# A change to a kernel

A Trainium2 kernel in raw Bass. Each change is traced through the code before it is run; then its result is given, and at the end why.

## The inputs

From the reference program:

~~~python
D_MODEL = 1024
BATCH = 1
SEQ = 512
DEPTH = 1
CHUNK = 64
N_META = 16
Q_BLOCK = 128
HEAD_DIM = 64
H_SB = 8
H_DIFF = 4
D_SB = H_SB * HEAD_DIM
D_DIFF = H_DIFF * 2 * HEAD_DIM
D_MIX = D_SB + D_DIFF
D_IN = 3 * D_SB + 3 * D_DIFF
N_BUCKETS = 32
MAX_DISTANCE = 128
N_EXPERTS = 32
TOP_K = 4
D_FF = D_MODEL
SWIGLU_ALPHA = 1.702
SWIGLU_LIMIT = 7.0
EXPERT_BLOCK = 128
NORM_EPS = 1e-6
SUBLN_EPS = 1e-5
NEG_BIG = -1e30
kernel_name = "hymba_stickbreak_diffattn_gptoss_moe"
_drawn_inputs = setup_inputs
def setup_inputs(seed: int = 0) -> dict:
    key = jax.random.key(seed)
    ks = jax.random.split(key, 20)
    f32 = jnp.float32
    nrm = lambda k, shape, s: jax.random.normal(k, shape, f32) * s
    return {
        "x": nrm(ks[0], (BATCH, SEQ, D_MODEL), 1.0),
        "meta_tokens": nrm(ks[1], (N_META, D_MODEL), 1.0),
        "rel_bias": nrm(ks[2], (N_BUCKETS, H_DIFF), 0.3),
        "attn_norm": 1.0 + nrm(ks[3], (DEPTH, D_MODEL), 0.02),
        "w_in": nrm(ks[4], (DEPTH, D_MODEL, D_IN), D_MODEL ** -0.5),
        "w_out": nrm(ks[5], (DEPTH, D_MIX, D_MODEL), D_MIX ** -0.5),
        "lambda_q1": nrm(ks[6], (DEPTH, HEAD_DIM), 0.1),
        "lambda_k1": nrm(ks[7], (DEPTH, HEAD_DIM), 0.1),
        "lambda_q2": nrm(ks[8], (DEPTH, HEAD_DIM), 0.1),
        "lambda_k2": nrm(ks[9], (DEPTH, HEAD_DIM), 0.1),
        "subln_gain": 1.0 + nrm(ks[10], (DEPTH, 2 * HEAD_DIM), 0.02),
        "ffn_norm": 1.0 + nrm(ks[11], (DEPTH, D_MODEL), 0.02),
        "w_router": nrm(ks[12], (DEPTH, D_MODEL, N_EXPERTS), D_MODEL ** -0.5),
        "b_router": nrm(ks[13], (DEPTH, N_EXPERTS), 0.01),
        "w1": nrm(ks[14], (DEPTH, N_EXPERTS, D_MODEL, 2 * D_FF), D_MODEL ** -0.5),
        "b1": nrm(ks[15], (DEPTH, N_EXPERTS, 2 * D_FF), 0.01),
        "w2": nrm(ks[16], (DEPTH, N_EXPERTS, D_FF, D_MODEL), D_FF ** -0.5),
        "b2": nrm(ks[17], (DEPTH, N_EXPERTS, D_MODEL), 0.01),
        "final_norm": 1.0 + nrm(ks[18], (D_MODEL,), 0.02),
    }
def setup_inputs(seed=0):
    import zlib
    import numpy as np
    out = dict(_drawn_inputs(seed))
    spreads = {}
    factors = {'lambda_k2': 4.229, 'b1': 8.0, 'b2': 8.0, 'final_norm': 2.905}
    for name, (base, spread) in spreads.items():
        noise = np.random.default_rng([zlib.crc32(name.encode()), seed]).standard_normal(out[name].shape)
        drawn = base * np.exp(spread * noise) if base else spread * noise
        out[name] = __import__('jax').numpy.asarray(drawn.astype(out[name].dtype))
    for name, factor in factors.items():
        out[name] = (out[name] * factor).astype(out[name].dtype)
    return out
~~~

## The kernel

This version passes the check below. Parts that the changes do not touch are left out, as marked.

~~~python
import numpy as np
import concourse.bass as bass
from concourse import mybir
from contextlib import ExitStack
F32 = mybir.dt.float32
BF16 = mybir.dt.bfloat16
I32 = mybir.dt.int32
U32 = mybir.dt.uint32
ACT = mybir.ActivationFunctionType
ALU = mybir.AluOpType
AX = mybir.AxisListType
P = 128
D = 1024
KT = D // P
T = 512
TT = T // P
META = 16
NKEY = META + T
HD = 64
HS, HF = 8, 4
NE, TOPK = 32, 4
SLOTS = 32
Q = P // SLOTS
QD = D // Q
THR = T // SLOTS
AHEAD = 64
MAXBLK = (T * TOPK + NE * (SLOTS - 1)) // SLOTS
NG = MAXBLK + 7
CH = 8192
# ... lines 30 to 55 left out
def shape_constants():
# ... lines 57 to 72 left out
    a[:, C_D] = np.arange(P) // SLOTS - spare
    a[:, C_B] = spare
    b = np.zeros((P, NCB), np.float32)
# ... lines 76 to 78 left out
    for t in range(TT):
        b[:, B_TOK + 3 * t] = np.arange(P)
        b[:, B_TOK + 3 * t + 1] = t
        b[:, B_TOK + 3 * t + 2] = 1.0
    hot = np.zeros((NE, NREL), np.float32)
# ... lines 84 to 88 left out
        self.eng, self.sem, self.n = eng, sem, 0
# ... lines 90 to 93 left out
def build(nc, I, out):
    ctx = ExitStack()
    with ctx:
        def sb(name, shape, dt=F32):
            return ctx.enter_context(nc.sbuf_tensor("sb_" + name, shape, dt))
        def sem(name):
            return ctx.enter_context(nc.semaphore(name))
        btab = nc.dram_tensor("btab", [HF, P, NREL], F32, kind="Internal")
        xfd = nc.dram_tensor("xfd", [Q * T + P, QD], F32, kind="Internal").ap()
        acc = nc.dram_tensor("accd", [Q * (T + SLOTS), QD], F32, kind="Internal").ap()
        def token_tile(table, t):
            return table[Q * P * t:Q * P * (t + 1), :].rearrange("(p c) n -> p (c n)", c=Q)
        arena = sb("arena", [P, 6 * CH])
        def slot(i):
            return arena[:, i * CH:(i + 1) * CH].rearrange("p (h k n) -> p h k n", h=2, k=KT)
        def w1t(par):
            return arena[:, 3 * par * CH:(3 * par + 2) * CH].rearrange("p (k n) -> p k n", k=KT)
        def w2t(par):
            return arena[:, (3 * par + 2) * CH:(3 * par + 3) * CH].rearrange("p (k n) -> p k n", k=KT)
        stick = arena[:, 0:CH]
# ... lines 114 to 119 left out
        dif = arena[:, CH:2 * CH]
# ... lines 121 to 127 left out
        ofs += HF * TT * P
        nmd, rsd, rid = (dif[:, ofs + i * 16:ofs + (i + 1) * 16].rearrange("p (b s) -> p b s", b=4)
                         for i in range(3))
        ofs += 48
        ssd, rinvd, nxd, nyd = (dif[:, ofs + i * HF * TT:ofs + (i + 1) * HF * TT] for i in range(4))
        ofs += 4 * HF * TT
        losc = dif[:, ofs:ofs + 2 * HF * META]
        ofs += 2 * HF * META
# ... lines 136 to 142 stand in the diff
        qs = arena[:, o:o + 4 * T].rearrange("p (f q) -> p f q", f=4)
        o += 4 * T
        qd = arena[:, o:o + 4 * T].rearrange("p (f q) -> p f q", f=4)
        o += 4 * T
        zmask = [arena[:, o + i * ZW:o + (i + 1) * ZW] for i in range(2)]
        assert o + 2 * ZW <= 4 * CH
        rrow = arena[:, 4 * CH - NKEY:4 * CH]
        assert o + 2 * ZW + NKEY <= 4 * CH
        res = arena[:, 4 * CH - TT * D:4 * CH].rearrange("p (t d) -> p t d", t=TT)
        o = 4 * CH
        h = arena[:, o:o + TT * D].rearrange("p (t d) -> p t d", t=TT)
        kT = arena[:, o:o + KT * NKEY].rearrange("p (f n) -> p f n", f=KT)
        o += KT * NKEY
        nT = arena[:, o:o + KT * NKEY].rearrange("p (k n) -> p k n", k=KT)
        mixT = arena[:, o:o + HF * T].rearrange("p (k n) -> p k n", k=HF)
        cstage = arena[:, o:o + NCB]
        o += KT * NKEY
        vreg = arena[:, o:o + 5 * D]
        v = vreg.rearrange("p (t d) -> p t d", t=5)
        o += 5 * D
        bias = arena[:, o:o + HF * NKEY].rearrange("p (h c) -> p h c", h=HF)
        bchunk = arena[0:NE, o:o + D]
        mid = arena[0:NE, o + D:o + D + D // 2].bitcast(BF16)
        o += HF * NKEY
        left = arena[:, o:6 * CH]
        gain = vreg[:, 0:D]
        turnd = vreg[:, 2 * D:2 * D + 5 * P].rearrange("p (i n) -> p i n", i=5)
        stage = [vreg[:, D:2 * D], vreg[:, 2 * D:3 * D]]
        stT = [vreg[:, (3 + i) * D:(4 + i) * D].rearrange("p (k n) -> p k n", k=KT) for i in range(2)]
        mx = vreg[0:META, 3 * D:4 * D]
# ... lines 173 to 177 left out
        route = arena[:, o - HF * NKEY:o]
        lg, gr, e32, oh = (route[:, i * P:(i + 1) * P] for i in range(4))
        lg, gr, e32 = (a.rearrange("p (t e) -> p t e", t=TT) for a in (lg, gr, e32))
        oh = oh.rearrange("p (k e) -> p k e", k=TOPK)
# ... lines 182 to 184 left out
        def turned(o):
            return work[:, o:o + QD].rearrange("p (k s) -> p k s", k=KT)
        xg = [work[:, 0:QD], work[:, QD:2 * QD]]
        xT = turned(2 * QD)
        gat = [work[:, 3 * QD:4 * QD], work[:, 4 * QD:5 * QD]]
        actT = turned(5 * QD)
        yb = [work[:, (6 + b) * QD:(7 + b) * QD] for b in range(2)]
# ... lines 192 to 197 left out
        assert o >= 3 * QD
# ... lines 199 to 236 left out
        sidx = sb("sidx", [P, NG], I32)
        etab = sb("etab", [1, NG], I32)
        btabi = sb("btabi", [1, NE], I32)
# ... lines 240 to 244 left out
        sm = sb("sm", [P, 50])
        ss, rs, rinv = sm[:, 0:5], sm[:, 5:13], sm[:, 13:18]
        gcol, nlam, lsum = sm[:, 22:23], sm[:, 23:24], sm[:, 24:26]
        nm, nx, ny, eps6, eps5 = sm[:, 29:33], sm[:, 33:34], sm[:, 34:35], sm[:, 35:36], sm[:, 38:39]
        ones1 = sm[:, 39:40]
        nx5, ny5 = sm[:, 40:45], sm[:, 45:50]
        PS = ctx.enter_context(nc.psum_tensor("PS", [P, 8, 512], F32))
        PF = PS[:, :, :].rearrange("p b n -> p (b n)")
        ca_in, cb_in, gain_in, meta_in = sem("ca_in"), sem("cb_in"), sem("gain_in"), sem("meta_in")
        x_in = [sem(f"x_in{t}") for t in range(TT)]
# ... lines 255 to 284 left out
        gather_turn, scatter_turn, idx_kept = sem("gather_turn"), sem("scatter_turn"), sem("idx_kept")
        added = sem("added")
# ... lines 287 to 290 left out
        w2_full = [[sem(f"w2_full{par}{c}") for c in range(2)] for par in range(2)]
        slots_ready, list_done, list_step, list_ready = (sem("slots_ready"), sem("list_done"),
                                                         sem("list_step"), sem("list_ready"))
        xg_in = [sem("xg_in0"), sem("xg_in1")]
        xT_ready, sel_ready = sem("xT_ready"), sem("sel_ready")
        up_done, y_done = sem("up_done"), sem("y_done")
        w1_read, w2_read = sem("w1_read"), sem("w2_read")
        gat_ready, sig_ready, hid_step, act_ready = sem("gat_ready"), sem("sig_ready"), sem("hid_step"), sem("act_ready")
# ... lines 299 to 304 stand in the diff
        EARLY = 8
        banks = [(2 * (u % 4), 2 * (u % 4) + 1) if g == 1 else (2 * (u % 4),)
                 for u, (g, _) in enumerate(units[:EARLY])]
        banks += [(3,), (4,), (5,), (3,), (4,)]
        banks += [(5,), (3, 4), (5,), (3,), (4, 5), (3,)] * 2 + [(4,)]
        PSTEPS = KT * (len(units) - EARLY)
        def evicted(u):
# ... lines 312 to 322 left out
        def w1v(e, c):
            return I["w1"][e, c * QD:(c + 1) * QD, :].rearrange("(p j) n -> p j n", j=2)
        def w2v(e, c):
            return I["w2"][e, 2 * c * QD:2 * (c + 1) * QD, :].rearrange("(p j) n -> p j n", j=4)
        def w2d(par, c):
            return w2t(par)[:, 4 * c:4 * c + 4, :]
        def quarters(row):
            return row.rearrange("p (c q m) -> p q c m", c=Q, q=Q)
        def quartered(row):
            return row.rearrange("p (q c m) -> p q c m", c=Q, q=Q)
        @block.sync
        def _(sp):
            sp.dma_start(mx, I["meta_tokens"]).then_inc(meta_in, 16)
            for t in range(TT):
                sp.dma_start(h[:, t, :], I["x"][t * P:(t + 1) * P, :]).then_inc(x_in[t], 16)
            sp.dma_start(acol[:, :], I["attn_cols"]).then_inc(gain_in, 16)
            def w_in_load(g):
                sp.dma_start(slot(g // 2)[:, g % 2], I["w_in"][:, g * 512:(g + 1) * 512]
                             .rearrange("(k p) n -> p k n", p=P)).then_inc(w_in_full[g], 16)
            w_in_load(0)
            sp.dma_start(gcol, I["subln_gain"].rearrange("a p -> p a")).then_inc(lam_in, 16)
            for j, n in enumerate(("lambda_q1", "lambda_k1", "lambda_q2", "lambda_k2")):
                sp.dma_start(lamv[:, j, :], I[n].to_broadcast([P, HD])).then_inc(lam_in, 16)
# ... lines 346 to 351 left out
            sp.dma_start(bias, bass.AP(btab, REL0 - META - (T - P), [[NREL - 1, P], [P * NREL, HF], [1, NKEY]]))\
                .then_inc(bias_in, 16)
            def wo_load(n):
                sp.dma_start(wo[:, n], I["w_out"][:, n * 512:(n + 1) * 512]
# ... lines 356 to 362 left out
            for t in range(TT):
                sp.dma_start(res[:, t, :], I["x"][t * P:(t + 1) * P, :]).then_inc(x_in[t], 16)
# ... lines 365 to 368 left out
            sp.dma_start(wr, I["w_router"].rearrange("(k p) e -> p k e", p=P)).then_inc(rout_in, 16)
            sp.dma_start(br, I["b_router"].to_broadcast([P, NE])).then_inc(rout_in, 16)
            sp.dma_start(fcol, I["ffn_cols"]).then_inc(rout_in, 16)
            sp.wait_ge(o_done, HF * TT)
            sp.dma_start(gain, I["ffn_row"].to_broadcast([P, D])).then_inc(gain_in, 16)
# ... lines 374 to 380 left out
            for t in range(TT):
# ... lines 382 to 386 left out
                else:
                    sp.wait_ge(op_done, 2 * TT)
                    sp.dma_start(w2d(0, 0), w2v(0, 0)).then_inc(w2_full[0][0], 16)
                    sp.wait_ge(xf_last, Q)
                sp.dma_start(token_tile(xfd, t),
                             stage[t % 2]).then_inc(xf_out[t], 16)
            sp.dma_start(acc[Q * T:Q * T + P, :], res[:, 0, 0:QD]).then_inc(h_out, 16)
            sp.dma_start(xfd[Q * T:Q * T + P, :], stage[1][:, 0:QD]).then_inc(xf_out[TT - 1], 16)
# ... lines 395 to 404 left out
            with sp.Fori(1, NE // 2) as i:
                for par in range(2):
                    e = sp.value_load(order[0:1, bass.ds(2 * i + par, 1)], min_val=0, max_val=NE - 1)
                    last = sp.value_load(btabi[0:1, bass.ds(2 * i + (par - 2), 1)], min_val=1, max_val=MAXBLK)
                    for c in range(4):
                        sp.wait_ge(w1_read, 4 * last + c)
                        sp.dma_start(w1t(par)[:, 2 * c:2 * c + 2, :],
                                     I["w1"][bass.ds(e, 1), c * QD:(c + 1) * QD, :]
                                     .rearrange("e (p j) n -> p (e j) n", j=2)).then_inc(w1_full[par][c], 16)
                    for c in range(2):
                        sp.wait_ge(w2_read if c == 0 else y_done, last)
# ... lines 416 to 425 stand in the diff
                sp.wait_ge(fin_odd if t % 2 else fin_ready, t // 2 + 1)
                sp.dma_start(out[t * P:(t + 1) * P, :], fg[:, t, :]).then_inc(out_out, 16)
            sp.wait_ge(out_out, 16 * TT)
        @block.gpsimd
        def _(pool):
            step = Steps(pool, pool_step)
            pool.dma_start(cstage, I["cb"]).then_inc(cb_in, 16)
            zero = Steps(pool, zeros_ready)
            zero(nc.gpsimd.memset(arena[:, 3 * CH + 8 * T:3 * CH + 8 * T + 2 * ZW], 0.0))
# ... lines 435 to 441 left out
            for c in range(3):
                src = I["b1"][:, c * D:(c + 1) * D] if c < 2 else I["b2"]
                pool.dma_start(bchunk, src).then_inc(bch_in, 16)
                pool.wait_ge(bch_in, 16 * (c + 1))
                cols = slice(c * D, (c + 1) * D)
# ... lines 447 to 452 left out
            nc.gpsimd.memset(ones1, 1.0).then_inc(ball_ready, 1)
# ... lines 454 to 483 left out
                nc.gpsimd.tensor_tensor(part[2], row, part[1], ALU.subtract).then_inc(late_gates, 1)
            def gather(n, b):
                if not (isinstance(n, int) and n == 0):
                    pool.wait_ge(gather_turn, n)
                pool.wait_ge(list_ready, n + 1)
                nc.gpsimd.tensor_tensor(sm[:, 36:37], ones1, ones1, ALU.mult).then_inc(gather_turn, 1)
                pool.indirect_dma_start(out=xg[b], out_offset=None, in_=xfd, in_offset=bass.IndirectOffsetOnAxis(
# ... lines 491 to 507 stand in the diff
            pool.wait_ge(h_out, 16 * (TT + 1))
            nc.gpsimd.tensor_tensor(sm[:, 37:38], ones1, ones1, ALU.mult).then_inc(scatter_turn, 1)
            nc.gpsimd.tensor_tensor(sm[:, 21:22], ones1, ones1, ALU.mult).then_inc(added, 2)
# ... lines 511 to 530 stand in the diff
            def rsqrt(src, y, n, eps):
                rows = slice(0, src.shape[0])
                step(nc.scalar.activation(y, src, ACT.Ln, scale=1.0 / n, bias=eps[rows]))
                act.activation(y, y, ACT.Exp, scale=-0.5).then_inc(rinv_ready, 1)
            act.preload_act_table_set("natural_log_exp_and_others")
            act.dma_start(ca[:, :], I["ca"]).then_inc(ca_in, 16)
            act.dma_start(ct, I["ct"]).then_inc(ca_in, 16)
            act.dma_start(hot, I["hot"]).then_inc(hot_in, 16)
            act.dma_start(rs[0:NE, 0:HF], I["rel_bias"]).then_inc(hot_in, 16)
            srcs = [mx] + [h[:, t, :] for t in range(TT)]
            act.wait_ge(eps_ready, 3)
            for i in range(5):
                rows = META if i == 0 else P
                act.wait_ge(meta_in if i == 0 else x_in[i - 1], 16)
# ... lines 545 to 547 left out
                act.activation(vreg[0:rows, part * D:(part + 1) * D], srcs[i], ACT.Square,
                               accum_out=ss[0:rows, i:i + 1]).then_inc(ss_done, 1)
            act.wait_ge(ss_done, 5)
            rsqrt(ss, rinv, D, eps6)
            act.wait_ge(root_first, 1)
            for i in range(5):
                rows = META if i == 0 else P
                act.activation(turnd[0:rows, i, 0:rows], ident[0:rows, 0:rows], ACT.Copy,
                               scale=rinv[0:rows, i:i + 1]).then_inc(diag_ready, 1)
            act.wait_ge(rrow_done, 1)
            act.activation(rrow[:, META:NKEY], PS[:, 1, :], ACT.Copy).then_inc(rrow_ready, 1)
            act.activation(rrow[:, 0:META], PS[:, 3, 0:META], ACT.Copy).then_inc(rrow_ready, 1)
            def value_copies(u0, u1):
                for u in range(u0, u1):
# ... lines 562 to 566 left out
                    act.activation(v[:, f, c0:c0 + 512], PS[:, banks[u][0], :], ACT.Copy, scale=rinv[:, f + 1:f + 2])\
# ... lines 568 to 570 left out
            def stick_gates(r, out, scale, ready):
                out2 = out.rearrange("p (s n) -> p s n", s=2)
                act.activation(out2[:, :, 0:512], PS[:, 0:2, :], ACT.Sigmoid, scale=scale).then_inc(ready, 1)
                act.activation(out2[:, :, 512:HW], PS[:, 2, 0:2 * (HW - 512)].rearrange("p (s n) -> p s n", s=2),
                               ACT.Sigmoid, scale=scale).then_inc(ready, 1)
# ... lines 576 to 590 left out
            for r in range(ROUNDS):
# ... lines 592 to 597 left out
                act.activation(wTx[:, 0:4, :], turned(5 * r), ACT.Copy).then_inc(wa_ready, 1)
# ... lines 599 to 603 left out
                act.activation(wTx[:, 4:6, :], turned(5 * r + 1)[:, 0:2, :], ACT.Copy).then_inc(wa_ready, 1)
# ... lines 605 to 610 left out
                act.activation(wTm[0:META, :, :], turned(5 * r + 3)[0:META, :, :], ACT.Copy).then_inc(wa_ready, 1)
                act.wait_ge(pv_done, r + 1)
                low, high = sorted(HALVES[r % 2])
                act.activation(qs[:, r // 2, :].rearrange("p (t q) -> p t q", q=P)[:, low:high + 1:high - low, :],
                               turned(5 * r + 4)[:, 0:2, :], ACT.Copy).then_inc(stick_ready, 1)
            value_copies(done, len(units))
            def diff_exp(i):
                w = META + P * (i % TT + 1)
                act.wait_ge(sc_ready, 2 * i + 2)
                for s in range(2):
                    sc = scb[i % 4][:, s, 0:w]
                    act.activation(sc, sc, ACT.Exp, scale=-1.0, bias=nmd[:, i % 4, s:s + 1],
                                   accum_out=rsd[:, i % 4, s:s + 1]).then_inc(p_ready, 1)
            def diff_copies(i):
                t = i % TT
                act.wait_ge(aT_done, i + 1)
                act.activation(aTb[i % 2][:, 0:t + 1, :],
                               PS[:, 4, 0:(t + 1) * P].rearrange("p (b q) -> p b q", q=P),
                               ACT.Copy).then_inc(aTx_ready, 1)
            def diff_squares(i):
# ... lines 631 to 633 left out
                act.activation(osq, oall[:, i, :], ACT.Square,
                               accum_out=ssd[:, i:i + 1]).then_inc(osq_done, 1)
            act.wait_ge(lo_done, 2)
            act.activation(losc, PS[:, 5, 0:2 * HF * META], ACT.Copy).then_inc(lo_ready, 1)
# ... lines 638 to 645 left out
            rsqrt(ssd, rinvd, 2 * HD, eps5)
            def token_root(t):
# ... lines 648 to 650 left out
                act.activation(stage[t % 2], res[:, t, :], ACT.Square, accum_out=ss[:, t:t + 1])\
                    .then_inc(hsq_done, 1)
                act.wait_ge(hsq_done, t + 1)
                rsqrt(ss[:, t:t + 1], rinv[:, t:t + 1], D, eps6)
            def token_scale(t):
                act.wait_ge(root_ready, t + 1)
                act.activation(quartered(stage[t % 2]), quarters(res[:, t, :]), ACT.Copy, scale=rinv[:, t:t + 1])\
                    .then_inc(scaled, 1)
            def token_copy(t):
# ... lines 660 to 662 left out
                act.activation(stT[t % 2].rearrange("p (b k) n -> p b k n", b=2),
                               PS[:, 4:6, :].rearrange("p b (k n) -> p b k n", k=4),
                               ACT.Copy).then_inc(xfT_ready, 1)
            def choice_exp(t):
                act.wait_ge(e4_in, t + 1)
                if t >= 2:
                    step(act.activation(e4, v8[:, t, 0:TOPK], ACT.Exp, bias=ntop[:, t:t + 1],
                                        accum_out=tot[:, t:t + 1]))
# ... lines 671 to 685 left out
            def sigmoid(n, b):
                act.wait_ge(gat_ready, n + 1)
                act.activation(PS[:, 2 + b, 0:QD], gat[b], ACT.Sigmoid, scale=HID_ALPHA).then_inc(sig_ready, 1)
            act.wait_ge(tab_ready, 1)
            nb = act.value_load(btabi[0:1, NE - 1:NE], min_val=1, max_val=MAXBLK)
            sigmoid(0, 0)
            with act.Fori(0, (MAXBLK + 1) // 2) as i:
                for b in range(2):
                    g = 2 * i + b
                    with act.If(g < nb):
                        act.preload_act_table(ACT.Sigmoid)
                        with act.If(g + 1 < nb):
                            sigmoid(g + 1, 1 - b)
# ... lines 699 to 714 stand in the diff
            nc.vector.memset(eps6, 1e-6).then_inc(eps_ready, 1)
# ... lines 716 to 721 stand in the diff
                step(nc.vector.tensor_scalar(nx[rows], src, 1.0 / n, eps, ALU.mult, ALU.add))
                step(nc.vector.tensor_scalar(ny[rows], y, y, nx[rows], ALU.mult, ALU.mult))
                step(nc.vector.tensor_scalar(ny[rows], ny[rows], -0.5, 1.5, ALU.mult, ALU.add))
                step(nc.vector.tensor_tensor(y, y, ny[rows], ALU.mult))
            def rsqrt_units(src, y, nx, ny, n, eps, ready, count):
                dve.wait_ge(ready, count)
                step(nc.vector.tensor_scalar(nx, src, 1.0 / n, eps, ALU.mult, ALU.add))
                step(nc.vector.tensor_tensor(ny, y, y, ALU.mult))
                step(nc.vector.tensor_tensor(ny, ny, nx, ALU.mult))
                step(nc.vector.tensor_scalar(ny, ny, -0.5, 1.5, ALU.mult, ALU.add))
# ... lines 732 to 743 left out
            for n, i in enumerate((1, 2, 3, 4, 0)):
                dve.wait_ge(tr_done, n + 1)
                s = 2 * (i % 4) if i else 2
                rows, c0 = (P, META + (i - 1) * P) if i else (META, 0)
                for b in range(2):
                    nc.vector.tensor_tensor(nT[:, 4 * b:4 * b + 4, c0:c0 + rows],
                                            PS[:, s + b, :].rearrange("p (k n) -> p k n", k=4)[:, :, 0:rows],
                                            acol[:, 4 * b:4 * b + 4].unsqueeze(2).to_broadcast([P, 4, rows]),
                                            ALU.mult).then_inc(nT_ready, 1)
            rsqrt_units(ss, rinv, nx5, ny5, D, 1e-6, rinv_ready, 1)
            nc.vector.memset(sm[:, 20:21], 0.0).then_inc(root_first, 1)
            def kept_copies(u0, u1):
                for u in range(u0, u1):
# ... lines 757 to 772 left out
                    else:
# ... lines 774 to 779 left out
                        nc.vector.tensor_scalar(part, part, rinv[0:META, 0:1], None, ALU.mult).then_inc(qk_ready, 1)
# ... lines 781 to 817 left out
            def scores(i):
# ... lines 819 to 828 left out
                if lo:
                    if hh == 0:
                        dve.wait_ge(lo_ready, 1)
                    for s in range(2):
                        nc.vector.tensor_tensor_reduce(
                            scb[c][:, s, 0:lo], losc[:, (s * HF + hh) * META:(s * HF + hh + 1) * META], bt[:, 0:lo],
                            1.0, FAR,
                            ALU.add, ALU.min, nmd[:, c, 2 + s:3 + s]).then_inc(dve_step, 1)
                        step.n += 1
                    dve.wait_ge(dve_step, step.n)
                for s in range(2):
                    nc.vector.tensor_tensor_reduce(
                        scb[c][:, s, lo:w], PS[:, n + s, 0:w - lo], bt[:, lo:w], 1.0,
                        nmd[:, c, 2 + s:3 + s] if lo else FAR,
                        ALU.add, ALU.min, nmd[:, c, s:s + 1]).then_inc(sc_ready, 1)
# ... lines 844 to 863 left out
            def half_rows(m):
                t, n = m % TT, m // TT
                dve.wait_ge(half_done, m + 1)
                dve.wait_ge(x_in[t], 32)
                part = res[:, t, n * 512:(n + 1) * 512]
                nc.vector.tensor_tensor(part, PS[:, 5, :], part, ALU.add).then_inc(half_kept, 1)
# ... lines 870 to 895 left out
            def token_rows(u):
                t, n = u // 2, u % 2
                dve.wait_ge(op_done, u + 1)
                nc.vector.tensor_tensor(res[:, t, n * 512:(n + 1) * 512], PS[:, u % 4, :],
                                        res[:, t, n * 512:(n + 1) * 512], ALU.add).then_inc(h_ready, 1)
# ... lines 901 to 908 left out
            def choose(t):
# ... lines 910 to 913 left out
                nc.vector.scalar_tensor_tensor(row, PS[:, 6 + t % 2, 0:NE], rinv[:, t:t + 1], br,
                                               ALU.mult, ALU.add).then_inc(lg_read, 1)
# ... lines 916 to 924 left out
            def weigh(t):
                row, part = e32[:, t, :], [g6[:, t, :, i] for i in range(3)]
                dve.wait_ge(e4_ready, t + 1)
                step(nc.vector.scalar_tensor_tensor(row, row, 1.0, gr[:, t, :], ALU.mult, ALU.mult,
                                                    accum_out=tot[:, t:t + 1]))
# ... lines 930 to 980 left out
            step(nc.vector.scalar_tensor_tensor(junk, PS[0:NE, 7, 0:NE], code, onesf, ALU.is_lt, ALU.mult,
                                                accum_out=rank))
            step(nc.vector.scalar_tensor_tensor(junk, ie0, rank, ct[0:NE, T_PL:T_PL + NE], ALU.is_equal, ALU.mult,
                                                accum_out=place))
# ... lines 985 to 993 left out
            def slot_list(n):
                e = dve.value_load(etab[0:1, n:n + 1] if isinstance(n, int) else etab[0:1, bass.ds(n, 1)],
                                   min_val=0, max_val=NE - 1)
                dve.wait_ge(list_done, n)
                slot_places(e, b64[:, bass.ds(n, 1)])
            def slot_rows(n, b, r):
                if not (isinstance(r, int) and r == 0):
                    dve.wait_ge(xg_in[b], r * 16)
                dve.wait_ge(list_done, n + 1)
                nc.vector.tensor_copy(c6[:, 0:6], PS[:, 5, 0:6]).then_inc(list_step, 1)
                dve.wait_ge(list_step, 4 * n + 1)
                nc.vector.tensor_scalar(c6[:, 6:7], c6[:, 4:5], float(P), c6[:, 3:4], ALU.mult, ALU.add)\
                    .then_inc(list_step, 1)
                nc.vector.tensor_scalar(c6[:, 7:8], c6[:, 5:6], ca[:, C_D:C_D + 1], ca[:, C_B:C_B + 1],
                                        ALU.mult, ALU.add).then_inc(list_step, 1)
                nc.vector.tensor_scalar(gates[:, bass.ds(n, 1)], c6[:, 0:1], c6[:, 1:2], c6[:, 2:3],
                                        ALU.add, ALU.add).then_inc(list_step, 1)
                dve.wait_ge(list_step, 4 * n + 4)
                nc.vector.tensor_scalar(gidx[:, b:b + 1], c6[:, 6:7], float(Q), c6[:, 7:8], ALU.mult, ALU.add)\
                    .then_inc(list_ready, 1)
                nc.vector.tensor_scalar(sidx[:, bass.ds(n, 1)], c6[:, 6:7], float(Q), c6[:, 7:8], ALU.mult, ALU.add)\
                    .then_inc(idx_kept, 1)
# ... lines 1016 to 1038 left out
            slot_list(1)
            step(nc.vector.scalar_tensor_tensor(ptab[:, :], prow[:, 2:NG], float(AHEAD), prow[:, 0:NG - 2],
                                                ALU.mult, ALU.add))
            step(nc.vector.tensor_copy(order[:, :], PS[0:1, 4, NE:2 * NE]))
            step(nc.vector.tensor_copy(btabi[:, :], PS[0:1, 4, 0:NE]))
            nc.vector.memset(nx, 0.0).then_inc(tab_ready, 1)
            def selector(n, b):
                nc.vector.tensor_scalar(selb[:, b, :], ca[:, C_EXP:C_EXP + 1].to_broadcast([P, SLOTS]),
                                        egf[:, bass.ds(n, 1)], None, ALU.is_equal).then_inc(sel_ready, 1)
            def turn_rows(b, r):
                dve.wait_ge(xg_in[b], r * 16 + 16)
                nc.vector.transpose(xT.rearrange("p (c j) s -> p c j s", j=2),
                                    xg[b].rearrange("p (c q j) -> p c j q", c=Q, j=2)).then_inc(xT_ready, 1)
# ... lines 1052 to 1057 left out
            def hidden(n, b, r):
                gate, lin = PS[:, b, 0:QD], PS[:, b, QD:2 * QD]
                dve.wait_ge(up_done, n + 1)
                nc.vector.tensor_scalar(gat[b], gate, HID_LIMIT, None, ALU.min).then_inc(gat_ready, 1)
                turn_rows(1 - b, r)
                nc.vector.tensor_scalar(lin, lin, HID_LIMIT, -HID_LIMIT, ALU.min, ALU.max).then_inc(hid_step, 1)
                dve.wait_ge(sig_ready, n + 1)
                nc.vector.tensor_tensor(gat[b], gat[b], PS[:, 2 + b, 0:QD], ALU.mult).then_inc(hid_step, 1)
                dve.wait_ge(hid_step, 2 * n + 2)
                nc.vector.scalar_tensor_tensor(gat[b], lin, 1.0, gat[b], ALU.add, ALU.mult).then_inc(act_ready, 1)
            def outputs(n, b):
                dve.wait_ge(y_done, n + 1)
                dve.wait_ge(added, n + 1)
                nc.vector.tensor_scalar(yb[b], PS[:, 4 + 2 * b, 0:QD], gates[:, bass.ds(n, 1)], None, ALU.mult)\
                    .then_inc(y_ready, 1)
                nc.vector.tensor_copy(sidc[:, b:b + 1], sidx[:, bass.ds(n, 1)]).then_inc(y_ready, 1)
            nb = dve.value_load(btabi[0:1, NE - 1:NE], min_val=1, max_val=MAXBLK)
            turn_rows(0, 0)
            selector(0, 0)
            selector(1, 1)
            slot_rows(1, 1, 0)
            slot_list(2)
            hidden(0, 0, 0)
            turn_hidden(0, 0)
            slot_rows(2, 0, 1)
            slot_list(3)
            slot_rows(3, 1, 1)
            slot_list(4)
            with dve.Fori(0, (MAXBLK + 1) // 2) as i:
                for b in range(2):
                    g = 2 * i + b
                    with dve.If(g < nb):
# ... lines 1090 to 1115 stand in the diff
            pe.wait_ge(consts_ready, 2)
            pe.wait_ge(hot_in, 32)
            for b in range(2):
                mm(PS[0:HF, b, 0:328], rs[0:NE, 0:HF], hot[:, b * 328:(b + 1) * 328],
                   start=True, stop=True).then_inc(brow_mm, 1)
            for i in (1, 2, 3, 4, 0):
                rows = META if i == 0 else P
                pe.wait_ge(meta_in if i == 0 else x_in[i - 1], 16)
# ... lines 1124 to 1129 left out
                for k in range(KT):
                    last = nc.tensor.transpose(PS[:, s + k // 4, (k % 4) * P:(k % 4) * P + rows],
                                               raw[0:rows, k * P:(k + 1) * P], ident[0:rows, 0:rows])
                last.then_inc(tr_done, 1)
            pe.wait_ge(nT_ready, 10)
            def root_rows():
                pe.wait_ge(ones_ready, 1)
                pe.wait_ge(diag_ready, 5)
                for i in range(1, 5):
                    mm(PS[:, 1, (i - 1) * P:i * P], osq, turnd[:, i, :], start=True, stop=True)
                mm(PS[:, 3, 0:META], osq[0:META, :], turnd[0:META, 0, 0:META], start=True, stop=True)\
                    .then_inc(rrow_done, 1)
            def project(k0, k1):
                for i in range(k0, k1):
# ... lines 1144 to 1157 left out
                    if g in (0, 3):
                        last = mm(PS[:, b, :], w[:, k, f * P:(f + 1) * P], nT[:, k, META:NKEY], **io)
                    elif g in (1, 4):
                        n = NKEY // 2
                        mm(PS[:, b, 0:n], w[:, k, f * P:(f + 1) * P], nT[:, k, 0:n], **io)
                        last = mm(PS[:, b + 1, 0:n], w[:, k, f * P:(f + 1) * P], nT[:, k, n:NKEY], **io)
                    elif f < 4:
                        last = mm(PS[:, b, :], nT[:, k, META + f * P:META + (f + 1) * P], w[:, k, :], **io)
                    else:
                        for c in range(4):
                            last = mm(PS[c * 32:c * 32 + META, b, 0:P], nT[:, k, 0:META],
# ... lines 1169 to 1171 left out
            def stick_scores(r):
# ... lines 1173 to 1176 left out
                def part(s, high, sem=None):
                    rows = slice(s * HD, (s + 1) * HD)
# ... lines 1179 to 1272 left out
            def diff_scores(i):
# ... lines 1274 to 1280 left out
                for s in range(2):
                    rows = slice(s * HD, (s + 1) * HD)
# ... lines 1283 to 1308 left out
            def diff_far_scores():
                for s in range(2):
                    rows = slice(s * HD, (s + 1) * HD)
# ... lines 1312 to 1416 left out
            mm(PS[0:NE, 7, 0:NE], onesf, keyd, start=True, stop=True).then_inc(codes_done, 1)
            pe.wait_ge(place_ready, 1)
            mm(PS[0:NE, 7, 0:NE], onesf, keyd, start=True, stop=True).then_inc(places_done, 1)
            def slot_product(n):
                pe.wait_ge(slots_ready, n * 5 + 5)
                for t in range(TT):
                    last = mm(PS[:, 5, 0:6], slots[:, t, :], g6c[:, t, :], start=t == 0, stop=t == TT - 1)
# ... lines 1424 to 1426 left out
            mm(PS[0:NE, 7, 0:2], later, nb2, start=True, stop=True).then_inc(bs_done, 1)
            pe.wait_ge(cmp_ready, 1)
            mm(PS[:, 5, 0:NG], onesb[0:NE, :], cmp, start=True, stop=True)
            mm(PS[:, 5, 128:128 + NG], nbrep, cmp, start=True, stop=True)
            mm(PS[:, 5, 256:256 + NG], erep, cin, start=True, stop=True)
            mm(PS[0:1, 4, 0:NE], ee[:, 1:2], at, start=True, stop=True)
            mm(PS[0:1, 4, NE:2 * NE], ee[:, 0:1], at, start=True, stop=True).then_inc(tab_done, 1)
            def places_of(n):
                both = pe.value_load(ptab[0:1, n:n + 1] if isinstance(n, int) else ptab[0:1, bass.ds(n, 1)],
                                     min_val=0, max_val=AHEAD * NE + NE)
                return both % AHEAD, both // AHEAD
            def group(c):
                return slice(c * SLOTS, (c + 1) * SLOTS)
            def up(g, at_place, par, b):
                w = w1t(par).rearrange("p k (a c n) -> p k a c n", a=4, c=Q)
                for k in range(KT):
                    if k % 2 == 0:
                        pe.wait_ge(w1_full[par][k // 2], (at_place // 2) * 16 + 16)
                    for c in range(Q):
                        last = mm(PS[group(c), b, :].rearrange("p (a n) -> p a n", a=4),
                                  xT[:, k, :], w[:, k, :, c, :], start=k == 0, stop=False)
                    if k % 2 == 1:
                        last.then_inc(w1_read, 1)
                pe.wait_ge(sel_ready, g + 1)
                bias1 = ball[:, 0:2 * D].rearrange("p (a c n) -> p a c n", a=4, c=Q)
                for c in range(Q):
                    last = mm(PS[group(c), b, :].rearrange("p (a n) -> p a n", a=4), selb[:, b, :],
                              bias1[:, :, c, :], start=False, stop=True)
                last.then_inc(up_done, 1)
            def up_of(g, at_place, b):
                pe.wait_ge(xT_ready, g + 1)
                with pe.If(at_place % 2 == 0):
# ... lines 1459 to 1462 left out
            def down(g, at_place, par, b):
                w = w2t(par)
                for k in range(KT):
                    if k % 4 == 0:
                        pe.wait_ge(w2_full[par][k // 4], (at_place // 2) * 16 + 16)
                    for n in range(Q):
                        last = mm(PS[group(n), 4 + 2 * b, 0:QD], actT[:, k, :],
                                  w[:, k, n * QD:(n + 1) * QD], start=False, stop=k == KT - 1)
# ... lines 1471 to 1473 left out
            def finish_block(g, at_place, par, b):
                pe.wait_ge(sel_ready, g + 1)
                for n in range(Q):
                    mm(PS[group(n), 4 + 2 * b, 0:QD], selb[:, b, :], ball[:, 2 * D + n * QD:2 * D + (n + 1) * QD],
                       start=True, stop=False)
                pe.wait_ge(actT_ready, g + 1)
                down(g, at_place, par, b)
                slot_product(g + 4)
            slot_product(1)
# ... lines 1483 to 1489 stand in the diff
            with pe.Fori(0, (MAXBLK + 1) // 2) as i:
                for b in range(2):
                    g = 2 * i + b
                    with pe.If(g < nb):
                        here, following = places_of(g)
                        with pe.If(here % 2 == 0):
                            finish_block(g, here, 0, b)
                        with pe.Else():
                            finish_block(g, here, 1, b)
                        pe.nop()
                        with pe.If(g + 2 < nb):
# ... lines 1501 to 1506 stand in the diff
    a, ct, b, hot = shape_constants()
    arrays = {}
    for name, value in inputs.items():
        value = np.ascontiguousarray(value)
        if name in ("x", "w_in", "w_out", "w_router", "w1", "b1", "w2", "b2"):
            value = value[0]
        if name == "final_norm":
            value = value[None]
        arrays["in_" + name] = value
    arrays["in_attn_cols"] = np.ascontiguousarray(arrays["in_attn_norm"].reshape(KT, P).T)
# ... lines 1517 to 1522 stand in the diff
    out = nc.dram_tensor("out", (T, D), F32, kind="ExternalOutput").ap()
    build(nc, aps, out)
    r = run_bass_kernel_spmd(nc, [arrays], core_ids=[0])
    return r.results[0]["out"].reshape(1, T, D)
~~~

## The check

Each version is built for the chip and then run in the instruction-level simulator with its race detector on. The run must end, and the outputs must be finite and agree with the reference within bounds. A version can fail by a data race, a semaphore race, a deadlock, NaN or inf, wrong values, a read of memory that it has not written, or a refusal by the build. The simulator fills memory that was never written with NaN and refuses most reads of bytes that still belong to an earlier tile.

## Change 1, to the kernel above

~~~diff
--- before.py
+++ after.py
@@ -136,7 +136,10 @@
         assert ofs <= CH
         fgain = arena[:, 0:D]
         fh = arena[:, D:5 * D].rearrange("p (t d) -> p t d", t=TT)
-        fsq = arena[:, 5 * D:9 * D].rearrange("p (t d) -> p t d", t=TT)
+        fsq = arena[:, 5 * D:6 * D]
+        places4 = arena[:, 6 * D:6 * D + T]
+        onehot = [arena[:, 6 * D + (1 + b) * T:6 * D + (2 + b) * T] for b in range(2)]
+        lastrow = arena[:, 6 * D + 3 * T:6 * D + 3 * T + 2]
         fg = arena[:, 9 * D:13 * D].rearrange("p (t d) -> p t d", t=TT)
         wo = slot(2)
         o = 3 * CH
@@ -299,6 +302,8 @@
         actT_ready, y_ready, y_out = sem("actT_ready"), sem("y_ready"), sem("y_out")
         acc_in, fin_sq, fin_ready, out_out = sem("acc_in"), sem("fin_sq"), sem("fin_ready"), sem("out_out")
         fin_gain, fin_root, fin_odd = sem("fin_gain"), sem("fin_root"), sem("fin_odd")
+        row_done, hot_ready, back_done, fin_sum = sem("row_done"), sem("hot_ready"), sem("back_done"), sem("fin_sum")
+        fin_turn = sem("fin_turn")
         units = [(g, i) for g in range(3) for i in range(5 if g == 2 else 4)]
         units += [(g, i) for i in range(4) for g in (3, 4, 5)] + [(5, 4)]
         is_v = [g in (2, 5) and f < 4 for g, f in units]
@@ -416,10 +421,12 @@
                         sp.dma_start(w2d(par, c),
                                      I["w2"][bass.ds(e, 1), 2 * c * QD:2 * (c + 1) * QD, :]
                                      .rearrange("e (p j) n -> p (e j) n", j=4)).then_inc(w2_full[par][c], 16)
-            nb = sp.value_load(btabi[0:1, NE - 1:NE], min_val=1, max_val=MAXBLK)
-            sp.wait_ge(up_done, nb)
+            nb = sp.value_load(btabi[0:1, NE - 1:NE], min_val=TOPK * T // SLOTS, max_val=MAXBLK)
+            ended = sp.value_load(btabi[0:1, NE - 2:NE - 1], min_val=1, max_val=MAXBLK)
+            sp.wait_ge(w1_read, 4 * ended + 3)
+            sp.dma_start(places4, I["places"]).then_inc(acc_in, 16)
             sp.dma_start(fgain, I["final_norm"].to_broadcast([P, D])).then_inc(acc_in, 16)
-            sp.wait_ge(y_out, nb * 16)
+            sp.wait_ge(added, nb)
             for t in range(TT):
                 sp.dma_start(fh[:, t, :], token_tile(acc, t)).then_inc(x_in[t], 16)
             for t in range(TT):
@@ -491,17 +498,21 @@
                     ap=gidx[:, b:b + 1], axis=0)).then_inc(xg_in[b], 16)
             def scatter(n, b):
                 pool.wait_ge(scatter_turn, n + 1)
-                pool.wait_ge(y_ready, 2 * n + 2)
+                pool.wait_ge(y_ready, 2 * n + 3)
                 nc.gpsimd.tensor_tensor(sm[:, 37:38], ones1, ones1, ALU.mult).then_inc(scatter_turn, 1)
                 pool.indirect_dma_start(out=acc, out_offset=bass.IndirectOffsetOnAxis(
                     ap=sidc[:, b:b + 1], axis=0), in_=yb[b], in_offset=None,
                     compute_op=ALU.add).then_inc(y_out, 16)
+            def landed(n):
+                pool.wait_ge(added, n + 2)
+                pool.wait_ge(y_out, n * 16 + 16)
+                nc.gpsimd.tensor_tensor(sm[:, 21:22], ones1, ones1, ALU.mult).then_inc(added, 1)
             for t in range(TT):
                 pool.wait_ge(xf_out[t], 32 if t == TT - 1 else 16)
             gather(0, 0)
             gather(1, 1)
             pool.wait_ge(tab_ready, 1)
-            nb = pool.value_load(btabi[0:1, NE - 1:NE], min_val=1, max_val=MAXBLK)
+            nb = pool.value_load(btabi[0:1, NE - 1:NE], min_val=TOPK * T // SLOTS, max_val=MAXBLK)
             for n in (2, 3):
                 pool.wait_ge(xT_ready, n - 1)
                 gather(n, n % 2)
@@ -511,20 +522,30 @@
             scatter(0, 0)
             pool.wait_ge(xT_ready, 3)
             gather(4, 0)
+            landed(0)
             with pool.Fori(0, MAXBLK // 2) as i:
                 for b in range(2):
                     g = 2 * i + (1 + b)
-                    with pool.If(g < nb):
-                        pool.wait_ge(added, g + 1)
-                        pool.wait_ge(y_out, g * 16)
-                        nc.gpsimd.tensor_tensor(sm[:, 21:22], ones1, ones1, ALU.mult).then_inc(added, 1)
+                    with pool.If(g + 2 < nb):
                         scatter(g, 1 - b)
                         pool.wait_ge(xT_ready, g + 3)
                         gather(g + 4, 1 - b)
+                        landed(g)
                     pool.nop()
-            pool.wait_ge(xg_in[0], (nb + 5) // 2 * 16)
-            pool.wait_ge(xg_in[1], (nb + 4) // 2 * 16)
-            pool.wait_ge(y_out, nb * 16)
+            pool.wait_ge(idx_kept, nb)
+            pool.wait_ge(acc_in, 32)
+            for b in range(2):
+                n = nb - 2 + (nb + b) % 2
+                nc.gpsimd.tensor_copy(lastrow[:, b:b + 1], sidx[:, bass.ds(n, 1)]).then_inc(row_done, 1)
+            for b in range(2):
+                pool.wait_ge(row_done, b + 1)
+                nc.gpsimd.tensor_scalar(onehot[b], places4, lastrow[:, b:b + 1], None, ALU.is_equal)\
+                    .then_inc(hot_ready, 1)
+            for t in (0, 1):
+                pool.wait_ge(fin_sum, t + 1)
+                nc.gpsimd.tensor_tensor(fg[:, t, :], fh[:, t, :], fgain, ALU.mult).then_inc(fin_gain, 1)
+            pool.wait_ge(xg_in[0], (nb + 3) // 2 * 16)
+            pool.wait_ge(xg_in[1], (nb + 2) // 2 * 16)
         @block.scalar
         def _(act):
             step = Steps(act, act_step)
@@ -699,16 +720,21 @@
                         act.nop()
                     act.nop()
             act.preload_act_table_set("natural_log_exp_and_others")
-            for u in (0, 2):
-                for t in (u, u + 1):
-                    act.wait_ge(x_in[t], 48)
-                    act.activation(fsq[:, t, :], fh[:, t, :], ACT.Square, accum_out=ss[:, t:t + 1]).then_inc(fin_sq, 1)
-                act.wait_ge(fin_sq, u + 2)
-                rsqrt(ss[:, u:u + 2], rinv[:, u:u + 2], D, eps6)
-            for u in (0, 2):
-                act.wait_ge(fin_root, u // 2 + 1)
-                act.activation(fg[:, u + 1, :], fg[:, u + 1, :], ACT.Copy, scale=rinv[:, u + 1:u + 2])\
-                    .then_inc(fin_odd, 1)
+            for t in range(TT):
+                act.wait_ge(fin_sum, t + 1)
+                if t >= 1:
+                    act.wait_ge(fin_sq, t)
+                act.activation(fsq, fh[:, t, :], ACT.Square, accum_out=ss[:, t:t + 1]).then_inc(fin_sq, 1)
+                act.wait_ge(fin_sq, t + 1)
+                if t % 2 == 1:
+                    u = t - 1
+                    rsqrt(ss[:, u:u + 2], rinv[:, u:u + 2], D, eps6)
+            act.wait_ge(fin_root, 1)
+            act.wait_ge(fin_gain, 2)
+            act.activation(fg[:, 1, :], fg[:, 1, :], ACT.Copy, scale=rinv[:, 1:2]).then_inc(fin_odd, 1)
+            act.wait_ge(fin_root, 2)
+            act.wait_ge(fin_turn, 2)
+            act.activation(fg[:, 3, :], fg[:, 3, :], ACT.Copy, scale=rinv[:, 3:4]).then_inc(fin_odd, 1)
         @block.vector
         def _(dve):
             step = Steps(dve, dve_step)
@@ -716,6 +742,7 @@
             nc.vector.memset(eps5, 1e-5).then_inc(eps_ready, 1)
             nc.vector.memset(ss, 1.0).then_inc(eps_ready, 1)
             nc.vector.memset(sm[:, 26:27], 1.0).then_inc(w1_read, 3)
+            nc.vector.memset(sm[:, 27:28], 1.0).then_inc(y_ready, 1)
             def rsqrt(src, y, n, eps, ready, count):
                 rows = slice(0, src.shape[0])
                 dve.wait_ge(ready, count)
@@ -1090,26 +1117,36 @@
                         with dve.If(g + 1 < nb):
                             hidden(g + 1, 1 - b, i + 1)
                             turn_hidden(g + 1, 1 - b)
+                            outputs(g, b)
+                            slot_rows(g + 4, b, i + 2)
+                            slot_list(g + 5)
+                            selector(g + 2, b)
                         with dve.Else():
-                            turn_rows(b, i + 1)
+                            outputs(g, b)
                         dve.nop()
-                        outputs(g, b)
-                        slot_rows(g + 4, b, i + 2)
-                        slot_list(g + 5)
-                        selector(g + 2, b)
                     dve.nop()
-            dve.wait_ge(acc_in, 16)
-            for u in (0, 2):
-                for t in (u, u + 1):
-                    dve.wait_ge(x_in[t], 48)
-                    nc.vector.tensor_tensor(fg[:, t, :], fh[:, t, :], fgain, ALU.mult).then_inc(fin_gain, 1)
-            for u in (0, 2):
+            def final_roots(u):
                 rsqrt_units(ss[:, u:u + 2], rinv[:, u:u + 2], nx5[:, u:u + 2], ny5[:, u:u + 2], D, 1e-6,
                             rinv_ready, 2 + TT + 1 + u // 2)
-                dve.wait_ge(fin_gain, u + 2)
                 nc.vector.tensor_scalar(nx5[:, 4:5], rinv[:, u:u + 1], 1.0, None, ALU.mult).then_inc(fin_root, 1)
-                nc.vector.tensor_scalar(fg[:, u, :], fg[:, u, :], rinv[:, u:u + 1], None, ALU.mult)\
-                    .then_inc(fin_ready, 1)
+            def final_sum(t):
+                dve.wait_ge(back_done, t + 1)
+                dve.wait_ge(x_in[t], 48)
+                rows = fh[:, t, :].rearrange("p (q n) -> p q n", q=Q)
+                nc.vector.tensor_tensor(rows, PS[:, t // 2:t // 2 + 7:2, (t % 2) * QD:(t % 2 + 1) * QD], rows, ALU.add)\
+                    .then_inc(fin_sum, 1)
+            for t in range(TT):
+                final_sum(t)
+            dve.wait_ge(fin_sum, TT)
+            dve.wait_ge(acc_in, 32)
+            for t in (2, 3):
+                nc.vector.tensor_tensor(fg[:, t, :], fh[:, t, :], fgain, ALU.mult).then_inc(fin_turn, 1)
+            final_roots(0)
+            dve.wait_ge(fin_gain, 2)
+            nc.vector.tensor_scalar(fg[:, 0, :], fg[:, 0, :], rinv[:, 0:1], None, ALU.mult).then_inc(fin_ready, 1)
+            final_roots(2)
+            dve.wait_ge(fin_turn, 2)
+            nc.vector.tensor_scalar(fg[:, 2, :], fg[:, 2, :], rinv[:, 2:3], None, ALU.mult).then_inc(fin_ready, 1)
         @block.tensor
         def _(pe):
             mm = nc.tensor.matmul
@@ -1483,7 +1520,7 @@
             pe.wait_ge(xT_ready, 1)
             up(0, 0, 0, 0)
             pe.wait_ge(tab_ready, 1)
-            nb = pe.value_load(btabi[0:1, NE - 1:NE], min_val=1, max_val=MAXBLK)
+            nb = pe.value_load(btabi[0:1, NE - 1:NE], min_val=TOPK * T // SLOTS, max_val=MAXBLK)
             slot_product(2)
             up_of(1, places_of(1)[0], 1)
             slot_product(3)
@@ -1501,6 +1538,14 @@
                             up_of(g + 2, following, b)
                         pe.nop()
                     pe.nop()
+            pe.wait_ge(hot_ready, 2)
+            pe.wait_ge(y_ready, 2 * nb)
+            for t in range(TT):
+                for b in range(2):
+                    for n in range(Q):
+                        last = mm(PS[:, 2 * n + t // 2, (t % 2) * QD:(t % 2 + 1) * QD], onehot[b][group(n), t * P:(t + 1) * P], yb[b][group(n), :],
+                                  start=b == 0, stop=b == 1, skip_group_check=True)
+                last.then_inc(back_done, 1)
 def kernel(**inputs):
     import concourse.bacc as bacc
     from concourse.bass_utils import run_bass_kernel_spmd
@@ -1517,6 +1562,7 @@
     arrays["in_ffn_cols"] = np.ascontiguousarray(arrays["in_ffn_norm"].reshape(KT, P).T)
     arrays["in_ffn_row"] = np.ascontiguousarray(
         arrays["in_ffn_norm"].reshape(Q, Q, D // Q // Q).swapaxes(0, 1).reshape(1, D))
+    arrays["in_places"] = (Q * np.arange(T)[None, :] + np.arange(P)[:, None] // SLOTS).astype(np.float32)
     arrays |= {"in_ca": a, "in_ct": ct, "in_cb": b, "in_hot": hot}
     nc = bacc.Bacc("TRN2", target_bir_lowering=False, num_devices=1, dynamic_dma_scratch_size=7168)
     aps = {n[3:]: nc.dram_tensor(n, v.shape, F32, kind="ExternalInput").ap() for n, v in arrays.items()}
~~~

### Trace

1. The hunks in order.
- Arena views: `fsq` shrinks to [P, D]; new `places4`, `onehot[0..1]` and `lastrow` in columns 6144 to 7682.
- Semaphores: adds `row_done`, `hot_ready`, `back_done`, `fin_sum`, `fin_turn`.
- sync: waits `w1_read`, then two DMAs on `acc_in`; reads `acc` after `added >= nb`.
- gpsimd: `y_ready` wait becomes 2n+3; `landed(n)` added; scatter loop stops at nb-3; then `lastrow`, `onehot`, and `fg` for t=0,1; `xg_in` drain counts change.
- scalar: squares wait `fin_sum`; one `fsq`.
- vector: memset adds 1 to `y_ready`; last trip runs only `outputs`; `final_sum` reads PSUM, then gains and roots.
- tensor: 32 matmuls into all eight banks, `back_done` per t.
- host: `in_places` [128, 512].

2. Is the arena free when `places4`, `fgain` and `fh` land? `w1t(0)` is columns 0 to 16383; all the new views end at 7682 and `fg` at 13312. Place 30 is the last even one. `w1_read` starts at 3 and gains 4 per block, so after block `ended`-1 it is 3+4*ended, exactly `sp.wait_ge(w1_read, 4 * ended + 3)`. The up matmuls of place 30 had waited on `w1_full`, so its loads are ordered too. Place 31 reads only `w1t(1)`. This closes, given that place 30 has a block.

3. Counts of `added`. It starts at 2; `landed(n)` waits n+2 and 16(n+1) of `y_out`, then makes it n+3. `outputs(2)` waits 3, which is `landed(0)`; `outputs(g)` waits g+1, which is `landed(g-2)`. The loop runs g=1 to nb-3, so `added` ends at nb. `outputs(nb-1)` waits nb and is met. MAXBLK is 95, so the loop reaches g=94, enough. `sp.wait_ge(added, nb)` therefore means that every issued scatter has landed before `acc` is read.

4. Counts of `y_ready`. One from the memset and two per block: after `outputs(n)` it is 2n+3, the new scatter wait. For the tail, 2nb = 1+2(nb-1)+1 is the increment on the `yb` write of block nb-1. VectorE is strict FIFO by the Trainium skill's PSUM page, and both increments belong to that engine. Block nb-2's `yb` is earlier. Closed.

5. Do the removed calls starve a waiter? With g up to nb-3, gathers run 0 to nb+1. `hidden(nb-1)` turns gather nb; `slot_rows(nb+2)` needs gather nb and `list_done` nb+3, from `slot_product(nb+2)` in `finish_block(nb-2)`. `slot_product(nb+3)` needs `slot_list(nb+3)`, made at g=nb-2. Gather nb+1 needs `slot_rows(nb+1)`, made at g=nb-3. Pool's last `xT_ready` wait is nb, while the turns reach nb+1. Drain counts over nb+2 gathers: even (nb+3)//2, odd (nb+2)//2, as written. No deadlock. A middle trip, g=40: `scatter(40)` waits y_ready 83, `gather(44)` needs list 44 from the same VectorE trip, `landed(40)` makes `added` 43, and `outputs(42)` waits 43.

6. Values. For a used slot `sidx` is 4*token + p//32; `places4[p, tok]` is the same expression; an empty slot gets `spare`, whose printed use points at rows past 2047, though its definition is left out. `n = nb - 2 + (nb + b) % 2`: nb=64 gives 62 and 63; nb=65 gives 64 and 63, so the parity is b each time. `pool.wait_ge(idx_kept, nb)` covers both columns. Group n of `yb` holds output chunk n, and bank 2n+t//2 receives it; `rows` with q=n reads it back. Correct.

7. Operand legality. Pool touches SBUF only. The matmul takes 32 rows starting at 0, 32, 64 or 96; the TensorE page allows these row tiles. The output is 256 fp32, half a bank. Row tile n writes only banks 2n and 2n+1, so no two row tiles share a bank. `start=b == 0` for t=1 clears bits of a bank whose t=0 group has already ended; the data stays. `final_sum` has one PSUM input.

8. Are earlier PSUM users done before the tail writes all banks? `y_ready >= 2*nb` follows `outputs(nb-1)`, which in VectorE order follows `slot_rows(nb+2)` (bank 5) and every `hidden`; the last sigmoid was waited on there. Closed.

9. Does the tail itself keep engines off one bank? For t=0 TensorE writes banks 0, 2, 4, 6, columns 0:256, and `last.then_inc(back_done, 1)`. For t=1 the bank is `2 * n + t // 2`, again 0, 2, 4, 6, now columns 256:512. `final_sum(0)` waits only `back_done >= 1` and `x_in[0] >= 48`, then reads `PS[:, 0:7:2, 0:QD]`, all 128 partitions. Between t=0 and t=1 the tensor engine waits for nothing: the loop holds only `mm` and the increment.

10. Could `x_in[0]` order it? It can only delay the read; it depends on `added >= nb` and a DMA, neither of which follows the t=1 matmuls. Since `added` reaches nb before `outputs(nb-1)`, the load starts early and may well have landed by `back_done` 1. The eight fp32 matmuls of t=1 then run while VectorE reads 1024 elements from the same four banks. The same happens for t=3 against `final_sum(2)` in banks 1, 3, 5, 7. t=2 against `final_sum(1)` uses different banks.

11. Disjoint columns do not help: the PSUM page says a TensorE write with a VectorE read in one bank × quadrant raises a collision, even at disjoint columns, and must be guarded by bank. Bytes do not overlap, so a detector that went by bytes alone would let it through.

12. Remaining tail. `fin_sum` gates the squares; `fin_sq` orders the reuse of `fsq`; Pool's gains wait `fin_sum` t+1 and `acc_in` 32; VectorE's wait `fin_sum` 4 and `acc_in` 32. `fg[:, 1]` waits `fin_gain` 2 and `fin_root` 1; `fg[:, 3]` waits `fin_turn` 2 and `fin_root` 2; on VectorE `fg[:, 0]` waits `fin_gain` 2 and `fg[:, 2]` waits `fin_turn` 2, each after its own `final_roots`. `rinv_ready` still gains one per pair. The `fin_odd` and `fin_ready` orders match the stores. Closed.

13. Weighing: counts, values and waits hold. The one fault found is step 9, an unordered TensorE write and VectorE read of the same banks, likely to overlap in time. The forecast is a PSUM bank conflict; the doubt is whether it is judged at bank level when the columns are disjoint.

Verdict before the run: it fails with a data race (chance of passing: 41 in 100).

### Result

The version failed with a data race.

~~~text
PsumBankConflict: PSUM bank conflict (core 0): DVE READ(PS) and the earlier PE WRITE(PS) both use PSUM bank 0, partitions 0-31, and nothing orders them: the earlier instruction is PE instruction #7142 and engine DVE is only synchronized with PE instructions through #7137.
Prior Instruction I-4270 :  PE Matmult out=[dt.float32@PS_set+256:[[4096, 128], [1, 256]]] in=[dt.float32@sb_work_set+1792:[[2560, 32], [1, 256]], dt.float32@sb_arena_set+7296:[[49152, 32], [1, 128]]] start_tensor_calc=False stop_tensor_calc=True tile_size=(32, 128) tile_position=(0, 0) 
Current Instruction I-2295 : DVE TensorTensor wait:S[x_in0]>=48 out=[dt.float32@sb_arena_set+1024:[[49152, 128], [1, 1024]]] in=[dt.float32@PS_set:[[4096, 128], [1024, 4], [1, 256]], dt.float32@sb_arena_set+1024:[[49152, 128], [1, 1024]]] op=AluOpType.add  update:S[fin_sum]++1
~~~

## Trying a fix

Step 9 found it: PE #7142 writes bank 0 from column 256, the t=1 half, while `final_sum(0)` reads that bank synchronized only through #7137. The wait must cover both token tiles of a bank set; `final_sum(2)` slips likewise against t=3 in banks 1, 3, 5, 7.

~~~diff
--- before.py
+++ after.py
@@ -1131,5 +1131,5 @@
                 nc.vector.tensor_scalar(nx5[:, 4:5], rinv[:, u:u + 1], 1.0, None, ALU.mult).then_inc(fin_root, 1)
             def final_sum(t):
-                dve.wait_ge(back_done, t + 1)
+                dve.wait_ge(back_done, t // 2 * 2 + 2)
                 dve.wait_ge(x_in[t], 48)
                 rows = fh[:, t, :].rearrange("p (q n) -> p q n", q=Q)
~~~

`final_sum(0)` and `final_sum(1)` now wait for count 2, after the last write to banks 0, 2, 4, 6; the other two wait for 4, the loop's final count. The t=2 and t=3 matmuls may still overlap the first two sums, but in odd banks. TensorE waits for nothing of the tail's sums, so no cycle arises. The remaining doubt is a second fault in the rewritten tail or in the left-out definition of `spare`. Chance of passing: 84 in 100.

The patched version passed the check.

The run confirms the patch, not on a chip: it cures the bank conflict, and the check reports no further fault. Each sum now waits for both tiles in its banks, no more order than the bank rule asks. It gives up the overlap of `final_sum(0)` with the t=1 matmuls, and of `final_sum(2)` with t=3's; that overlap was the fault. The wait for t=2 and t=3 was not tested alone. The increment in the tensor loop could be mended instead.

## Why change 1 failed

The rule is per bank and quadrant, as the Trainium skill's PSUM page states it: a TensorE write and a VectorE read there must be ordered even where their columns are disjoint. Before the change the tail had no matmuls and no PSUM read: it loaded `acc` into `fh` after every scatter and worked in SBUF alone. On a chip the collision raises an error, and the reads mostly return wrong data.

The trace in hindsight. Step 9 decided it, with step 11 supplying the bank rule. The doubt left in step 13, whether disjoint columns are judged by bank, is settled: the checker objects at bank level. Step 10's claim that `x_in[0]` cannot order the read is borne out, since the blamed instruction carries that wait. The t=3 against `final_sum(2)` pair has the same form, but no message named it; the patch covers it. Steps 2 and 6 leaned on left-out definitions of the block table and `spare`; the patched version keeps those lines, and the check found no fault there.

To carry over. When a loop of matmuls packs two results into one PSUM bank and signals after each, check that every write into the bank and quadrants being read is ordered with the read, whichever columns it covers. Either the reader waits for the write, or the later write waits for the reader.
